# A change to a kernel

A Trainium2 kernel in raw Bass. Each change is traced through the code before it is run; then its result is given, and at the end why.

## The inputs

From the reference program:

~~~python
D_MODEL = 1024
BATCH = 1
SEQ = 1024
DEPTH = 2
DEC_BATCH = 1
DEC_SEQ = 1024
PAST_LEN = 128
N_MIXERS = 2
HEAD_DIM = 64
N_HEADS_A = 16
DILATIONS = ((128, 1), (512, 4), (2048, 16))
N_DIL = len(DILATIONS)
DIL_BLOCK_Q = 64
N_BUCKETS = 32
T5_MAX_DISTANCE = 1024
N_HEADS_B = 16
GRID_W = 64
NA_KH = 8
NA_KW = 16
NA_COL_BLOCK = 16
NA_KEY_COLS = NA_COL_BLOCK + NA_KW
N_GROUPS = 4
EXPERTS_PER_GROUP = 8
N_EXPERTS = N_GROUPS * EXPERTS_PER_GROUP
TOP_K = 2
D_EXPERT = 512
ALPHA = (2 * DEPTH) ** 0.25
BETA = (8 * DEPTH) ** -0.25
N_A_LAYERS = (DEPTH + 1) // 2
N_B_LAYERS = DEPTH // 2
LN_EPS = 1e-5
NEG_INF = -1e30
kernel_name = "hybrid_dilated_neighbourhood_hmoe_encoder"
_drawn_inputs = setup_inputs
def setup_inputs(seed: int = 0) -> dict:
    key = jax.random.key(seed)
    ks = jax.random.split(key, 17)
    f32 = jnp.float32
    def nrm(k, shape, scale):
        return jax.random.normal(k, shape, f32) * scale
    da = N_HEADS_A * HEAD_DIM
    db = N_HEADS_B * HEAD_DIM
    return {
        "x_prompt": nrm(ks[0], (BATCH, SEQ, D_MODEL), 1.0),
        "x_sample": nrm(ks[1], (DEC_BATCH, DEC_SEQ, D_MODEL), 1.0),
        "t5_table": nrm(ks[2], (N_BUCKETS, N_HEADS_A), 0.5),
        "w_qkv_a": nrm(ks[3], (N_A_LAYERS, D_MODEL, N_DIL * 3 * da), D_MODEL ** -0.5),
        "w_o_a": nrm(ks[4], (N_A_LAYERS, da, D_MODEL), BETA * da ** -0.5),
        "w_qkv_b": nrm(ks[5], (N_B_LAYERS, D_MODEL, 3 * db), D_MODEL ** -0.5),
        "w_o_b": nrm(ks[6], (N_B_LAYERS, db, D_MODEL), BETA * db ** -0.5),
        "rpb_b": nrm(ks[7], (N_B_LAYERS, N_HEADS_B, 2 * NA_KH - 1, 2 * NA_KW - 1), 0.5),
        "ln_g": 1.0 + nrm(ks[8], (DEPTH, 2, D_MODEL), 0.02),
        "ln_b": nrm(ks[9], (DEPTH, 2, D_MODEL), 0.02),
        "w_rg": nrm(ks[10], (DEPTH, D_MODEL, N_GROUPS), D_MODEL ** -0.5),
        "b_rg": nrm(ks[11], (DEPTH, N_GROUPS), 0.01),
        "w_re": nrm(ks[12], (DEPTH, D_MODEL, N_EXPERTS), D_MODEL ** -0.5),
        "b_re": nrm(ks[13], (DEPTH, N_EXPERTS), 0.01),
        "w1": nrm(ks[14], (DEPTH, N_EXPERTS, D_MODEL, D_EXPERT), D_MODEL ** -0.5),
        "w3": nrm(ks[15], (DEPTH, N_EXPERTS, D_MODEL, D_EXPERT), D_MODEL ** -0.5),
        "w2": nrm(ks[16], (DEPTH, N_EXPERTS, D_EXPERT, D_MODEL), BETA * D_EXPERT ** -0.5),
    }
def setup_inputs(seed=0):
    import zlib
    import numpy as np
    out = dict(_drawn_inputs(seed))
    spreads = {}
    factors = {'t5_table': 2.685, 'b_rg': 7.175, 'b_re': 6.652}
    for name, (base, spread) in spreads.items():
        noise = np.random.default_rng([zlib.crc32(name.encode()), seed]).standard_normal(out[name].shape)
        drawn = base * np.exp(spread * noise) if base else spread * noise
        out[name] = __import__('jax').numpy.asarray(drawn.astype(out[name].dtype))
    for name, factor in factors.items():
        out[name] = (out[name] * factor).astype(out[name].dtype)
    return out
~~~

## The kernel

This version passes the check below. Parts that the changes do not touch are left out, as marked.

~~~python
from contextlib import ExitStack, contextmanager
import math
import numpy as np
import concourse.bass as bass
from concourse import mybir
F32 = mybir.dt.float32
F32R = mybir.dt.float32r
BF16 = mybir.dt.bfloat16
I32 = mybir.dt.int32
U32 = mybir.dt.uint32
ALU = mybir.AluOpType
ACT = mybir.ActivationFunctionType
AX = mybir.AxisListType
P = 128
D = 1024
# ... lines 16 to 18 left out
TOKENS = N_SEQ * SEQ
TILES = TOKENS // P
SEQ_TILES = SEQ // P
HALF = 512
HEADS = 16
# ... lines 24 to 32 left out
GRID_H = SEQ // GRID_W
NA_KH = 8
NA_KW = 16
N_GROUPS = 4
PER_GROUP = 8
N_EXPERTS = N_GROUPS * PER_GROUP
TOP_K = 2
# ... lines 40 to 46 left out
BLOCKS = (TOKENS * TOP_K - N_EXPERTS) // P + N_EXPERTS
SLOTS = (BLOCKS + 1) * P
MAX_BLOCKS_OF_ONE = TOKENS // P
EXPERT_PIECES = 12
W13_PIECES = 8
W2_PIECES = 4
# ... lines 53 to 90 left out
def grid_tiles():
    out = []
    for i in range(GRID_H // 2):
        lo = min(max(2 * i - NA_KH // 2, 0), GRID_H - NA_KH)
# ... lines 95 to 112 left out
class Scratch:
    def __init__(self, nc):
        def dram(name, shape):
            return nc.dram_tensor(name, shape, F32, kind="Internal").ap()
        self.bias_rows = dram("bias_rows", (HEADS, N_ROW))
        self.bias_a = dram("bias_a", (HEADS, P, B_COLS))
        self.rpb_rows = dram("rpb_rows", (HEADS * (2 * NA_KH - 1), 2 * GRID_W - 1))
        self.rpb_raw = dram("rpb_raw", (HEADS, P, NA_TN * GRID_W))
        self.bias_b = dram("bias_b", (HEADS, P, (NA_TN + IN_TN) * GRID_W))
        self.qT = dram("qT", (N_SEQ * N_DIL, HEADS, 2, HD, SEQ))
        self.kT = dram("kT", (N_SEQ * N_DIL, HEADS, 2, HD, SEQ))
        self.v = dram("v", (N_SEQ * N_DIL, SEQ, D))
        self.o = dram("o", (N_DIL, PAIRS, TOKENS, OROW))
        self.x1 = dram("x1", (TOKENS, D))
        self.x2 = dram("x2", (TOKENS, D))
        self.ys = dram("ys", (SLOTS, D))
# ... lines 129 to 131 left out
    def sem(name):
        taken.append(nc.alloc_semaphore(f"{tag}_{name}"))
        return taken[-1]
# ... lines 135 to 139 left out
def project_qkv(nc, tag, x, w, ident, classes, qT, kT, v, clear=(), bias=None):
    with ExitStack() as ctx:
        def sb(name, shape, dt=F32):
            return ctx.enter_context(nc.sbuf_tensor(f"{tag}_{name}", shape, dt))
        sem = ctx.enter_context(phase_semaphores(nc, tag))
        n_g = len(classes)
        PASSES = SEQ // HALF
        KH = KC // 2
        COLS = HALF // 2
        PRODUCTS = 7
        W_RING, RAW_RING, BANKS, ROWS = 3, 5, 6, 5
# ... lines 151 to 166 left out
        w_hi = sb("w_hi", [P, W_RING, KH, COLS], F32R)
        w_lo = sb("w_lo", [P, W_RING, KH, COLS], F32R)
# ... lines 169 to 173 left out
        x_loaded = [sem(f"x_loaded{i}") for i in range(ROWS)]
# ... lines 175 to 233 left out
        with nc.Block() as block:
# ... lines 235 to 434 left out
            def _(act):
# ... lines 436 to 465 left out
                def finish(p):
# ... lines 467 to 471 left out
                    for u in range(2):
# ... lines 473 to 477 left out
                        low = low_units(n) + 2 * (m - 3) + u
# ... lines 479 to 632 left out
class BiasWork:
    def __init__(self, scratch, rpb, c_edge, c_inner):
        self.scratch, self.rpb, self.c_edge, self.c_inner = scratch, rpb, c_edge, c_inner
def bias_rows(nc, t5_table, c_bucket, stored_rows):
    with ExitStack() as ctx:
        sem = ctx.enter_context(phase_semaphores(nc, "br"))
# ... lines 639 to 664 left out
def dilated_attention(nc, ident, scratch):
# ... lines 666 to 682 left out
    with ExitStack() as ctx:
        def sb(name, shape, dt=F32):
            return ctx.enter_context(nc.sbuf_tensor(f"da_{name}", shape, dt))
        sem = ctx.enter_context(phase_semaphores(nc, "da"))
# ... lines 687 to 708 left out
        summed = sem("summed")
# ... lines 710 to 910 left out
def first(t):
    return isinstance(t, int) and t == 0
def row_broadcast(row):
    return bass.AP(row.tensor, row.offset, [[0, P], [1, row.shape[-1]]])
def merge_and_norm(nc, tag, n_g, x, w_o, gain, shift, w_rg, b_rg, w_re, b_re, ident, logits, scratch):
# ... lines 916 to 921 left out
    with ExitStack() as ctx:
        def sb(name, shape, dt=F32):
            return ctx.enter_context(nc.sbuf_tensor(f"{tag}_{name}", shape, dt))
        def ps(name, shape):
            return ctx.enter_context(nc.psum_tensor(f"{tag}_{name}", shape, F32))
        sem = ctx.enter_context(phase_semaphores(nc, tag))
# ... lines 928 to 932 left out
        gain_sb = sb("gain", [P, D])
        shift_sb = sb("shift", [P, D])
        o_in = sb("o_in", [P, 2, n_g, PAIRS * OROW])
        x_in = sb("x_in", [P, 2, D])
        low = sb("low", [P, HEADS])
        gap, part, mass, weight = (sb(n, [P, n_g, HEADS]) for n in ("gap", "part", "mass", "weight"))
        total = sb("total", [P, HEADS])
# ... lines 940 to 950 left out
        x1 = sb("x1", [P, 2, D])
# ... lines 952 to 959 left out
        x_loaded = [sem(f"x_loaded{i}") for i in range(2)]
# ... lines 961 to 980 left out
        with nc.Block() as block:
# ... lines 982 to 1131 left out
            def _(dve):
# ... lines 1133 to 1137 left out
                def weigh_first(t):
# ... lines 1139 to 1151 left out
                    dve.tensor_tensor(by_branch(gap[:]), by_pair(low[:]).unsqueeze(1).to_broadcast([P, n_g, PAIRS, 2]),
                                      stat(u, 0), ALU.subtract).then_inc(gapped, 1)
                def weigh_rest(t):
# ... lines 1155 to 1158 left out
                    dve.tensor_tensor(by_branch(mass[:]), by_branch(part[:]), stat(u, 1), ALU.mult).then_inc(massed, 1)
# ... lines 1160 to 1163 left out
                    dve.reciprocal(inverse[:], total[:]).then_inc(inverted, 1)
                    dve.wait_ge(inverted, t + 1)
                    dve.tensor_tensor(weight[:], part[:], inverse[:].unsqueeze(1).to_broadcast([P, n_g, HEADS]),
                                      ALU.mult).then_inc(weighted, 1)
# ... lines 1168 to 1182 left out
                def lo(t):
# ... lines 1184 to 1188 left out
                def add_residual(t):
                    dve.wait_ge(x_loaded[t % 2], 16 * (t // 2 + 1))
# ... lines 1191 to 1197 left out
                def measure(t):
                    u = t % 2
                    for h in range(2):
                        dve.wait_ge(added, 2 * t + h + 1)
                        dve.bn_stats(stats[:, h, :], res[:, bass.ts(h, HALF)]).then_inc(halves, 1)
                    dve.wait_ge(halves, 2 * t + 2)
                    dve.sem_inc(stepped, 1)
# ... lines 1205 to 1208 left out
                def centre(t):
                    u = t % 2
                    dve.wait_ge(guessed, t + 1)
                    dve.scalar_tensor_tensor(out=check[:], in0=mean_var[:, u, 1:2], scalar=guess[:, u],
                                             in1=guess[:, u], op0=ALU.mult, op1=ALU.mult).then_inc(checked, 1)
# ... lines 1214 to 1217 left out
                    dve.scalar_tensor_tensor(out=centred[:], in0=res[:], scalar=mean_var[:, u, 0:1], in1=gain_sb[:],
                                             op0=ALU.subtract, op1=ALU.mult).then_inc(gained, 1)
                def finish(t):
                    u = t % 2
                    dve.wait_ge(checked, t + 1)
                    dve.tensor_scalar(fix[:], check[:], -0.5, 1.5, ALU.mult, ALU.add).then_inc(fixed, 1)
                    dve.wait_ge(fixed, t + 1)
                    dve.tensor_tensor(rstd[:], guess[:, u], fix[:], ALU.mult).then_inc(rooted, 1)
# ... lines 1226 to 1230 left out
                    dve.scalar_tensor_tensor(out=x1[:, u], in0=centred[:], scalar=rstd[:], in1=shift_sb[:],
                                             op0=ALU.mult, op1=ALU.add).then_inc(x1_done, 1)
# ... lines 1233 to 1270 left out
class Routing:
    def __init__(self, ctx, nc, tag):
        def sb(name, shape, dt=F32):
            return ctx.enter_context(nc.sbuf_tensor(f"{tag}_{name}", shape, dt))
        self.logits = sb("logits", [P, TILES, N_GROUPS + N_EXPERTS])
        self.gates = sb("gates", [P, TILES, TOP_K])
        self.slots = sb("slots", [P, TILES, TOP_K], U32)
        self.tokens = sb("tokens", [P, BLOCKS + 2], U32)
# ... lines 1279 to 1288 stand in the diff
        self.w2_loaded = [sem(f"w2_loaded{i}") for i in range(W2_PIECES // 2)]
    def load_w13(self, eng, e, side, i):
        w = (self.w1, self.w3)[i // 2][bass.ds(e, 1), (i % 2) * HALF:(i % 2 + 1) * HALF, :]
        at = side * W13_PIECES + 2 * i
        dst = self.w13_raw[:, at:at + 2, :] if isinstance(at, int) else self.w13_raw[:, bass.ds(at, 2), :]
        return eng.dma_start(dst.rearrange("p a (k f) -> p (a k) f", k=2),
                             w.rearrange("a (k p) f -> p (a k) f", p=P))
    def split_first(self, act, pieces):
        for p in pieces:
            if p % 2 == 0:
                act.wait_ge(self.w13_loaded[p // 2], 32)
            act.activation(self.w_hi[:, p, :], self.w13_raw[:, p, :], ACT.Copy)
    def load_w2(self, eng, e, i):
        src = self.w2[bass.ds(e, 1), 2 * i * P:2 * (i + 1) * P, :].rearrange("a (k p) n -> p (a k) n", p=P)
        return eng.dma_start(self.w2_raw[:, 2 * i:2 * i + 2, :], src)
def route_tokens(nc, tag, routing, weights, const, scratch):
    with ExitStack() as ctx:
        def sb(name, shape, dt=F32):
            return ctx.enter_context(nc.sbuf_tensor(f"{tag}_{name}", shape, dt))
        sem = ctx.enter_context(phase_semaphores(nc, tag))
        T, G, N, E, B = TILES, N_GROUPS, PER_GROUP, N_EXPERTS, BLOCKS + 1
# ... lines 1310 to 1320 left out
        in_group, rank, one1, one2, either, base_in, picked = (sb(n, [P, T, N]) for n in (
# ... lines 1322 to 1327 left out
        n_rows, ends, starts, passed = (sb(n, [P, E]) for n in ("n_rows", "ends", "starts", "passed"))
        passed_by = sb("passed_by", [P, 2])
        expert_side = sb("expert_side", [1, 2, B])
        expert, side = expert_side[:, 0], expert_side[:, 1]
        change, used, new, count, fetch, ahead, after, pack = (sb(n, [1, B]) for n in (
            "change", "used", "new", "count", "fetch", "ahead", "after", "pack"))
        term = sb("term", [1, B - 1])
        total = sb("total", [1, 1])
# ... lines 1336 to 1342 left out
        bounded, expert_turned, expert_copied = sem("bounded"), sem("expert_turned"), sem("expert_copied")
# ... lines 1344 to 1357 left out
        with nc.Block() as block:
            @block.sync
            def _(sp):
                loaded = weights.w13_loaded
                for i in range(len(loaded)):
                    sp.sem_inc(loaded[i], 16)
                    weights.load_w13(sp, 0, 0, i).then_inc(loaded[i], 16)
                for i in range(len(loaded)):
                    sp.wait_ge(loaded[i], 32)
                    weights.load_w13(sp, 1, 1, i).then_inc(loaded[i], 16)
            @block.tensor
            def _(pe):
# ... lines 1370 to 1375 left out
                pe.wait_ge(bounded, 1)
# ... lines 1377 to 1386 left out
                done.then_inc(inverted, 1)
            @block.scalar
            def _(act):
                act.wait_ge(shifted, 1)
# ... lines 1391 to 1399 stand in the diff
                                   ).then_inc(tokens_marked, 1)
            @block.gpsimd
            def _(pool):
                steps_done = [0]
                def link(ins):
                    steps_done[0] += 1
                    ins.then_inc(table_chain, 1)
                    pool.wait_ge(table_chain, steps_done[0])
                def put(row, values):
                    link(pool.tensor_copy(routing.table[:, row, :], values))
# ... lines 1410 to 1418 stand in the diff
                link(pool.tensor_tensor(new[:], change[:], used[:], ALU.mult))
                link(pool.tensor_scalar(count[:], expert, 1.0, float(E), ALU.add, ALU.min))
                link(pool.tensor_scalar(fetch[:], count[:], float(E - 2), None, ALU.is_le))
                link(pool.tensor_tensor(fetch[:], fetch[:], new[:], ALU.mult))
                link(pool.tensor_scalar(ahead[:], count[:], 1.0, float(E - 1), ALU.add, ALU.min))
                link(pool.tensor_scalar(after[:], count[:], float(E - 1), None, ALU.min))
# ... lines 1425 to 1429 left out
                put(routing.PACK, pack[:])
                put(routing.SIDE, expert_side[:, 1])
                put(routing.FETCH, fetch[:])
                put(routing.AHEAD, ahead[:])
# ... lines 1434 to 1439 stand in the diff
                def link(ins):
                    steps_done[0] += 1
                    ins.then_inc(chain, 1)
                    dve.wait_ge(chain, steps_done[0])
                def tt(out, a, b, op):
                    link(dve.tensor_tensor(out, a, b, op))
# ... lines 1446 to 1454 left out
                dve.tensor_tensor(g_shift[:], g_log, wide(o["g_max"], G), ALU.subtract).then_inc(shifted, 1)
# ... lines 1456 to 1464 left out
                dve.tensor_tensor(o["gap"], o["max2"], o["max1"], ALU.subtract).then_inc(shifted, 1)
# ... lines 1466 to 1468 left out
                flat = [x[:].rearrange("p e t -> p (e t)") for x in (running, resets, ps_total)]
                link(dve.tensor_tensor_scan(flat[0], flat[1], flat[2], 0.0, ALU.mult, ALU.add))
                link(dve.tensor_scalar(n_rows[:], running[:, :, T - 1], 1.0, P - 1.0, ALU.max, ALU.add))
                link(dve.tensor_copy(rows_u[:], n_rows[:]))
# ... lines 1473 to 1478 stand in the diff
                tt(base[:], ps_less[:], base[:], ALU.add)
                tt(of_group[:], base[:].rearrange("p t (g n) -> p t g n", g=G), by_group(g_one[:]), ALU.mult)
                link(dve.tensor_reduce(base_in[:], of_group[:].rearrange("p t g n -> p t n g"), AX.X, ALU.add))
                for k, which in enumerate((one1, one2)):
                    tt(picked[:], which[:], base_in[:], ALU.mult)
                    link(dve.tensor_reduce(slot[:, :, k], picked[:], AX.X, ALU.add))
                link(dve.tensor_copy(routing.slots[:], slot[:]))
                link(dve.tensor_scalar(slot_bits[:, 0], routing.slots[:], 7, None, ALU.logical_shift_right))
                link(dve.tensor_scalar(slot_bits[:, 1], routing.slots[:], P - 1, None, ALU.bitwise_and))
                link(dve.tensor_copy(block_of[:], slot_bits[:, 0]))
                link(dve.tensor_copy(offset[:], slot_bits[:, 1]))
# ... lines 1490 to 1499 stand in the diff
                                      iota[:].unsqueeze(1).unsqueeze(1).to_broadcast([P, T // PARTS, TOP_K, P]),
                                      offset[:, ts].unsqueeze(3).to_broadcast([P, T // PARTS, TOP_K, P]), ALU.is_equal
                                      ).then_inc(offsets_marked, 1)
                dve.wait_ge(exped, 1)
                link(dve.tensor_reduce(o["g_sum"], g_exp[:], AX.X, ALU.add))
# ... lines 1505 to 1513 left out
def experts(nc, tag, routing, weights, ident, scratch):
    with ExitStack() as ctx:
        def sb(name, shape, dt=F32):
            return ctx.enter_context(nc.sbuf_tensor(f"{tag}_{name}", shape, dt))
        def ps(name, shape):
# ... lines 1519 to 1524 stand in the diff
        w13_raw, w2_raw = weights.w13_raw, weights.w2_raw
        w_hi = weights.w_hi
        w2_high = sb("w2_high", [P, W2_PIECES, D], F32R)
        w_lo = sb("w_lo", [P, EXPERT_PIECES, D], F32R)
        x_row = sb("x_row", [P, D])
# ... lines 1530 to 1541 left out
        w13_loaded, w2_loaded = weights.w13_loaded, weights.w2_loaded
        picked = sem("picked")
        stepped = sem("stepped")
        x_loaded = sem("x_loaded")
        x_turned = sem("x_turned")
        x_hi = sem("x_hi")
        x_lo = sem("x_lo")
        w13_hi = sem("w13_hi")
        w1_lo = sem("w1_lo")
        w3_lo = sem("w3_lo")
        w13_used = sem("w13_used")
        w2_hi = sem("w2_hi")
        w2_lo = sem("w2_lo")
        w2_used = sem("w2_used")
        gated = sem("gated")
        hidden_done = sem("hidden_done")
        h_turned = sem("h_turned")
        h_hi = sem("h_hi")
        h_lo = sem("h_lo")
# ... lines 1561 to 1566 stand in the diff
            return eng.value_load(at, min_val=0, max_val=most)
        class Block:
            def __init__(self, eng, b):
                word = entry(eng, routing.PACK, b, 1024 * N_EXPERTS + 16 * N_EXPERTS + 15)
# ... lines 1571 to 1580 stand in the diff
            @block.sync
            def _(sp):
                def load_w13(e, side, loads_before, lo_before):
                    for i in range(W13_LOADS):
                        sp.wait_ge((w1_lo, w3_lo)[i // 2], lo_before + 2 * (i % 2) + 2)
                        sp.wait_ge(w13_loaded[i], 16 * loads_before + 16)
                        weights.load_w13(sp, e, side, i).then_inc(w13_loaded[i], 16)
# ... lines 1588 to 1593 left out
                    sp.wait_ge(y_done, 2 * b + 4)
                    sp.dma_start(scratch.ys[bass.ds(b * P, P), :], y[:]).then_inc(y_stored, 16)
                def body(b, at):
                    store_y(b - 2)
                    next_w13(b, at.count)
# ... lines 1599 to 1607 stand in the diff
                    sp.wait_ge(w13_loaded[i], 16 * N_EXPERTS + 16)
            @block.tensor
            def _(pe):
                pe.sem_inc(x_turned, 2)
                pe.sem_inc(w13_used, W13_PIECES)
                pe.sem_inc(w2_used, W2_PIECES)
                pe.sem_inc(h_turned, 1)
                def turn_x(b):
                    pe.wait_ge(x_loaded, 16 * b + 16)
# ... lines 1617 to 1622 left out
                def products(out, stationary, moving, k_first, k_last):
                    hi, lo = stationary
# ... lines 1625 to 1628 left out
                def up(b, n):
                    pe.wait_ge(x_lo, 2 * b + 2)
                    pe.wait_ge(hidden_done, b + 1)
                    for p in range(W13_PIECES):
                        pe.wait_ge((w1_lo, w3_lo)[p // W1_PIECES], W1_PIECES * (n + 1) + p % W1_PIECES + 1)
# ... lines 1634 to 1640 left out
                def down(b, n):
                    pe.wait_ge(h_lo, b + 1)
                    pe.wait_ge(y_done, 2 * b + 2)
                    for k in range(FC):
                        pe.wait_ge(w2_lo, W2_PIECES * (n + 1) + k + 1)
# ... lines 1646 to 1662 left out
                def body(b, at):
                    up(b, at.count)
                    turn_x(b + 1)
                    down(b - 1, at.before)
                    turn_h(b)
# ... lines 1668 to 1670 left out
            def split_w13(eng, b, n, side, pieces, part):
                for p in pieces:
                    at = side * W13_PIECES + p
                    raw = w13_raw[:, p, :] if first(b) else w13_raw[:, bass.ds(at, 1), :].rearrange("p a n -> p (a n)")
                    if part == "hi":
                        if p % 2 == 0:
                            eng.wait_ge(w13_loaded[p // 2], 16 * n + 16)
                        eng.wait_ge(w13_used, W13_PIECES * b + p + 1)
                        eng.activation(w_hi[:, p, :], raw, ACT.Copy).then_inc(w13_hi, 1)
                    else:
                        eng.wait_ge(w13_hi, W13_PIECES * n + p + 1)
                        eng.tensor_tensor(w_lo[:, p, :], raw, w_hi[:, p, :].bitcast(F32), ALU.subtract
                                          ).then_inc((w1_lo, w3_lo)[p // W1_PIECES], 1)
            @block.scalar
            def _(act):
                act.sem_inc(w13_hi, 2 * W13_PIECES)
                act.sem_inc(w2_hi, W2_PIECES)
# ... lines 1688 to 1690 left out
                def silu(b):
                    act.wait_ge(w13_used, W13_PIECES * b + W13_PIECES + 4)
                    act.wait_ge(h_turned, b + 1)
                    act.activation(gate[:], ps_gate[:], ACT.Silu).then_inc(gated, 1)
                def x_parts(b):
                    for h in range(2):
                        act.wait_ge(x_turned, 2 * b + h + 3)
                        act.wait_ge(w13_used, W13_PIECES * b + W13_PIECES)
                        act.activation(xT_hi[:, 4 * h:4 * h + 4, :], ps_x[:, h], ACT.Copy).then_inc(x_hi, 1)
                def split_w2(b, n):
                    for k in range(W2_PIECES):
                        if k % 2 == 0:
                            act.wait_ge(w2_loaded[k // 2], 16 * n)
                        act.wait_ge(w2_used, W2_PIECES * b + k + 1)
                        act.activation(w2_high[:, k, :], w2_raw[:, k, :], ACT.Copy).then_inc(w2_hi, 1)
                def h_parts(b):
                    act.wait_ge(h_turned, b + 2)
                    act.wait_ge(w2_used, W2_PIECES * b + W2_PIECES)
# ... lines 1709 to 1719 left out
                def body(b, at):
                    h_parts(b - 1)
                    block_of(b, at)
# ... lines 1723 to 1725 left out
            def _(dve):
                dve.sem_inc(y_done, 2)
                dve.sem_inc(w1_lo, 2 * W1_PIECES)
                dve.sem_inc(w2_lo, 2 * W2_PIECES)
                dve.sem_inc(hidden_done, 1)
                def multiply(b):
                    dve.wait_ge(gated, b + 1)
                    dve.wait_ge(w13_used, W13_PIECES * b + 2 * W13_PIECES)
                    dve.tensor_tensor(gate[:], gate[:], ps_up[:], ALU.mult).then_inc(hidden_done, 1)
# ... lines 1735 to 1740 left out
                def outputs(b):
                    dve.wait_ge(y_stored, 16 * b + 16)
                    dve.wait_ge(w2_used, W2_PIECES * b + 2 * W2_PIECES)
                    for h in range(2):
                        dve.tensor_copy(y[:, bass.ts(h, HALF)], ps_y[:, h, :]).then_inc(y_done, 1)
                def h_parts(b):
                    dve.wait_ge(h_hi, b + 1)
                    dve.tensor_tensor(hT_lo[:], ps_h[:], hT_hi[:].bitcast(F32), ALU.subtract).then_inc(h_lo, 1)
                def split_w2(b, n):
                    for k in range(W2_PIECES):
                        p = W13_PIECES + k
                        dve.wait_ge(w2_hi, W2_PIECES * n + k + 1)
                        dve.tensor_tensor(w_lo[:, p, :], w2_raw[:, k, :], w2_high[:, k, :].bitcast(F32), ALU.subtract
                                          ).then_inc(w2_lo, 1)
                def block_of(b, at):
                    with dve.If(at.next_new > 0):
                        split_w13(dve, b + 1, at.count + at.next_new, at.next_side, range(W1_PIECES), "lo")
                    multiply(b)
                    x_parts(b + 1)
                    with dve.If(at.new > 0):
                        split_w2(b, at.count)
# ... lines 1762 to 1767 stand in the diff
                    block_of(b, at)
                    outputs(b - 1)
                    h_parts(b)
                over_blocks(dve, body)
                outputs(used_blocks(dve) - 1)
            @block.gpsimd
# ... lines 1774 to 1779 stand in the diff
                    pool.wait_ge(picked, b + 1)
                    pool.sem_inc(stepped, 1)
                    pool.indirect_dma_start(out=x_row[:], out_offset=None, in_=scratch.x1,
                                            in_offset=bass.IndirectOffsetOnAxis(ap=column[:, 0:1], axis=0)
                                            ).then_inc(x_loaded, 16)
                def next_w2(b, n):
                    after = entry(pool, routing.AFTER, b, N_EXPERTS - 1)
                    for i in range(W2_LOADS):
                        pool.wait_ge(w2_lo, W2_PIECES * (n + 1) + 2 * i + 2)
                        weights.load_w2(pool, after, i).then_inc(w2_loaded[i], 16)
                def body(b, at):
                    with pool.If(at.next_new > 0):
                        split_w13(pool, b + 1, at.count + at.next_new, at.next_side, range(W1_PIECES, W13_PIECES), "lo")
                    gather_x(b + 2)
                    with pool.If(at.new > 0):
# ... lines 1795 to 1801 stand in the diff
                pool.wait_ge(x_loaded, 16 * used_blocks(pool) + 32)
# ... lines 1803 to 1809 stand in the diff
        def sb(name, shape, dt=F32):
            return ctx.enter_context(nc.sbuf_tensor(f"{tag}_{name}", shape, dt))
# ... lines 1812 to 1818 stand in the diff
        stats = sb("stats", [P, 2, 6])
        mean_var = sb("mean_var", [P, 2, 2])
        power = sb("power", [P, 1])
        guess = sb("guess", [P, 2, 1])
        check, fix, rstd = (sb(n, [P, 1]) for n in ("check", "fix", "rstd"))
        centred = sb("centred", [P, D])
# ... lines 1825 to 1831 stand in the diff
        weighted = sem("weighted")
        summed = sem("summed")
        halves = sem("halves")
        aggregated = sem("aggregated")
        var_done = sem("var_done")
# ... lines 1837 to 1839 left out
        rooted = sem("rooted")
        gained = sem("gained")
        done_rows = sem("done_rows")
        stepped = sem("stepped")
        stored = [sem(f"stored{i}") for i in range(2)]
# ... lines 1845 to 1857 stand in the diff
                def gather(t):
                    if t >= RING:
                        pool.wait_ge(summed, 2 * (t - RING) + 2)
                    for k in range(TOP_K):
                        pool.indirect_dma_start(out=y_in[:, t % RING, k, :], out_offset=None, in_=scratch.ys,
                                                in_offset=bass.IndirectOffsetOnAxis(
                                                    ap=routing.slots[:, t, k:k + 1], axis=0)
                                                ).then_inc(gathered[t % RING], 16)
# ... lines 1866 to 1874 left out
            def _(act):
                act.activation(alphas[:], ident[:], ACT.Copy, scale=ALPHA).then_inc(alphas_done, 1)
                def weigh(t):
                    if t >= 2:
                        act.wait_ge(summed, 2 * (t - 2) + 2)
# ... lines 1880 to 1890 left out
                for i in range(2):
                    act.wait_ge(stored[i], 16 * (TILES // 2))
            @block.tensor
            def _(pe):
                pe.wait_ge(alphas_done, 1)
# ... lines 1896 to 1904 stand in the diff
                    for h in range(2):
                        for k in range(TOP_K):
                            done = pe.matmul(ps_r[:, t % SETS, h, :], weights[:, t % 2, k, :],
                                             y_in[:, t % RING, k, bass.ts(h, HALF)], start=False, stop=(k == TOP_K - 1))
                        done.then_inc(summed, 1)
            @block.vector
            def _(dve):
                def measure(t):
                    u = t % 2
                    for h in range(2):
                        dve.wait_ge(summed, 2 * t + h + 1)
                        dve.bn_stats(stats[:, h, :], ps_r[:, t % SETS, h, :]).then_inc(halves, 1)
                    dve.wait_ge(halves, 2 * t + 2)
                    dve.sem_inc(stepped, 1)
# ... lines 1919 to 1922 left out
                def normalise(t):
                    u = t % 2
                    dve.wait_ge(guessed, t + 1)
                    dve.scalar_tensor_tensor(out=check[:], in0=mean_var[:, u, 1:2], scalar=guess[:, u],
                                             in1=guess[:, u], op0=ALU.mult, op1=ALU.mult).then_inc(checked, 1)
                    if t >= 1:
                        dve.wait_ge(done_rows, t)
                    dve.scalar_tensor_tensor(out=centred[:], in0=ps_r[:, t % SETS].rearrange("p h n -> p (h n)"),
                                             scalar=mean_var[:, u, 0:1], in1=gain_sb[:], op0=ALU.subtract,
                                             op1=ALU.mult).then_inc(gained, 1)
                    dve.wait_ge(checked, t + 1)
                    dve.tensor_scalar(fix[:], check[:], -0.5, 1.5, ALU.mult, ALU.add).then_inc(fixed, 1)
                    dve.wait_ge(fixed, t + 1)
                    dve.tensor_tensor(rstd[:], guess[:, u], fix[:], ALU.mult).then_inc(rooted, 1)
# ... lines 1937 to 1940 left out
                    dve.scalar_tensor_tensor(out=x2[:, u], in0=centred[:], scalar=rstd[:], in1=shift_sb[:],
                                             op0=ALU.mult, op1=ALU.add).then_inc(done_rows, 1)
                dve.wait_ge(const_loaded, 32)
# ... lines 1944 to 1948 left out
def grid_attention(nc, ident, scratch):
# ... lines 1950 to 1958 left out
    with ExitStack() as ctx:
        def sb(name, shape, dt=F32):
            return ctx.enter_context(nc.sbuf_tensor(f"ga_{name}", shape, dt))
        sem = ctx.enter_context(phase_semaphores(nc, "ga"))
# ... lines 1963 to 1983 left out
        summed = sem("summed")
# ... lines 1985 to 1989 left out
        with nc.Block() as block:
# ... lines 1991 to 2000 left out
            def _(sp):
# ... lines 2002 to 2006 left out
                for u in range(len(units)):
                    hp, s = units[u]
                    if u >= 2:
                        sp.wait_ge(summed, (u - 1) * JOBS)
# ... lines 2011 to 2025 left out
            def _(pe):
# ... lines 2027 to 2053 left out
                def outputs(j):
# ... lines 2055 to 2067 left out
                    done.then_inc(summed, 1)
# ... lines 2069 to 2078 left out
            def _(dve):
                dve.memset(q_top[HD:P, :, 0, :], 0.0).then_inc(q_zeroed, 1)
                dve.memset(q_top[0:HD, :, 1, :], 0.0).then_inc(q_zeroed, 1)
                def add_bias(j):
# ... lines 2083 to 2091 left out
                    dve.sem_inc(stepped, 1)
# ... lines 2093 to 2097 left out
                def place(j):
                    u, i, head, c0, n, col = work[j]
                    dve.wait_ge(summed, j + 1)
# ... lines 2101 to 2109 left out
            def _(act):
# ... lines 2111 to 2122 left out
                def copy(j):
                    u, i, head, c0, n, col = work[j]
                    if j >= 2:
                        act.wait_ge(summed, j - 1)
# ... lines 2127 to 2140 left out
class Constants:
    def __init__(self, ctx, nc, ident):
        def sb(name, shape, dt=F32):
            return ctx.enter_context(nc.sbuf_tensor(f"const_{name}", shape, dt))
        self.ident = ident
        self.iota = sb("iota", [P, P])
        self.token = sb("token", [P, TILES])
        self.raw = sb("raw", [P, P])
        self.less = sb("less", [P, P], F32R)
        self.ones = sb("ones", [P, P], F32R)
        self.ones_row = sb("ones_row", [P, N_EXPERTS])
        self.first_row = sb("first_row", [P, 1])
        self.turns = sb("turns", [P, N_EXPERTS])
def load_constants(nc, const, c_ident, c_iota, c_token, c_less, c_first_row, c_turns):
    loaded, filled = nc.alloc_semaphore("const_loaded"), nc.alloc_semaphore("const_filled")
    with nc.Block() as block:
        @block.sync
        def _(sp):
            sp.dma_start(const.raw[:], c_less).then_inc(loaded, 16)
            sp.dma_start(const.ident[:], c_ident).then_inc(loaded, 16)
            sp.dma_start(const.iota[:], c_iota).then_inc(loaded, 16)
            sp.dma_start(const.token[:], c_token).then_inc(loaded, 16)
            sp.dma_start(const.first_row[:], c_first_row).then_inc(loaded, 16)
            sp.dma_start(const.turns[:], c_turns).then_inc(loaded, 16)
# ... lines 2165 to 2171 left out
        def _(dve):
            dve.memset(const.ones_row[:], 1.0).then_inc(filled, 1)
def build(nc, a, y):
    scratch = Scratch(nc)
    with nc.sbuf_tensor("ident", [P, P], F32) as ident, ExitStack() as kept:
        const = Constants(kept, nc, ident)
        load_constants(nc, const, a["c_ident"], a["c_iota"], a["c_token"], a["c_less"], a["c_first_row"],
                       a["c_turns"])
        def finish_layer(tag, layer, n_g, x, w_o, out):
            with ExitStack() as ctx:
                routing = Routing(ctx, nc, tag)
                merge_and_norm(nc, f"{tag}_mn", n_g, x, w_o, a["ln_g"][layer, 0], a["ln_b"][layer, 0],
# ... lines 2184 to 2193 stand in the diff
                    clear=(scratch.ys,), bias=bias)
        dilated_attention(nc, ident, scratch)
        finish_layer("a", 0, N_DIL, a["x"], a["w_o_a"][0], scratch.x2)
        project_qkv(nc, "qb", scratch.x2, a["w_qkv_b"][0], ident, (1,), scratch.qT, scratch.kT, scratch.v)
        grid_attention(nc, ident, scratch)
        finish_layer("b", 1, 1, scratch.x2, a["w_o_b"][0], y)
def kernel(x_prompt, x_sample, t5_table, w_qkv_a, w_o_a, w_qkv_b, w_o_b, rpb_b, ln_g, ln_b,
# ... lines 2201 to 2203 left out
    arrays = dict(
        x=np.concatenate([np.asarray(x_prompt)[0], np.asarray(x_sample)[0]]),
        t5_table=t5_table, w_qkv_a=w_qkv_a, w_o_a=w_o_a, w_qkv_b=w_qkv_b, w_o_b=w_o_b, rpb_b=rpb_b, ln_g=ln_g,
        ln_b=ln_b, w_rg=w_rg, b_rg=b_rg, w_re=w_re, b_re=b_re, w1=w1, w3=w3, w2=w2, **small_constants())
# ... lines 2208 to 2215 left out
~~~

## The check

Each version is built for the chip and then run in the instruction-level simulator with its race detector on. The run must end, and the outputs must be finite and agree with the reference within bounds. A version can fail by a data race, a semaphore race, a deadlock, NaN or inf, wrong values, a read of memory that it has not written, or a refusal by the build. The simulator fills memory that was never written with NaN and refuses most reads of bytes that still belong to an earlier tile.

## Change 1, to the kernel above

~~~diff
--- before.py
+++ after.py
@@ -1279,10 +1279,10 @@
         self.table = sb("table", [1, 6, BLOCKS + 1], I32)
         (self.PACK, self.TOTAL, self.SIDE, self.FETCH, self.AHEAD, self.AFTER) = range(6)
 class ExpertWeights:
-    def __init__(self, ctx, nc, tag, w1, w3, w2):
+    def __init__(self, lasting, ctx, nc, tag, w1, w3, w2):
         sem = ctx.enter_context(phase_semaphores(nc, f"{tag}_raw"))
         self.w1, self.w3, self.w2 = w1, w3, w2
-        self.w13_raw = ctx.enter_context(nc.sbuf_tensor(f"{tag}_w13_raw", [P, 2 * W13_PIECES, D], F32))
+        self.w13_raw = lasting.enter_context(nc.sbuf_tensor(f"{tag}_w13_raw", [P, 2 * W13_PIECES, D], F32))
         self.w2_raw = ctx.enter_context(nc.sbuf_tensor(f"{tag}_w2_raw", [P, W2_PIECES, D], F32))
         self.w_hi = ctx.enter_context(nc.sbuf_tensor(f"{tag}_w_hi", [P, W13_PIECES, D], F32R))
         self.w13_loaded = [sem(f"w13_loaded{i}") for i in range(W13_PIECES // 2)]
@@ -1391,9 +1391,10 @@
                 act.activation(g_exp[:], g_shift[:], ACT.Exp).then_inc(exped, 1)
                 act.wait_ge(shifted, 2)
                 act.activation(one["gap_exp"][:], one["gap"][:], ACT.Exp).then_inc(exped, 1)
-                weights.split_first(act, range(W13_PIECES))
+                weights.split_first(act, range(W13_PIECES - 2))
                 act.wait_ge(expert_turned, 1)
                 act.activation(expert_side[:], ps_expert[:], ACT.Copy).then_inc(expert_copied, 1)
+                weights.split_first(act, range(W13_PIECES - 2, W13_PIECES))
                 act.wait_ge(blocks_marked, 1)
                 for t in range(T):
                     act.activation(token_at[:, t], at_block[:, t], ACT.Copy, scale=token[:, t:t + 1]
@@ -1410,9 +1411,6 @@
                 link(pool.memset(routing.table[:], 0))
                 link(pool.memset(change[:, 0:1], 1.0))
                 link(pool.memset(pack[:], 0.0))
-                pool.wait_ge(weights.w13_loaded[W13_PIECES // 2 - 1], 32)
-                for i in range(W2_PIECES // 2):
-                    weights.load_w2(pool, 0, i).then_inc(weights.w2_loaded[i], 16)
                 pool.wait_ge(expert_copied, 1)
                 link(pool.tensor_scalar(used[:], expert, float(E), None, ALU.is_lt))
                 link(pool.tensor_tensor(change[:, 1:B], expert_side[:, 0, 1:B], expert_side[:, 0, 0:B - 1], ALU.subtract))
@@ -1434,6 +1432,9 @@
                 put(routing.AFTER, after[:])
                 link(pool.tensor_scalar(total[:], ends[0:1, E - 1:E], 1.0 / P, None, ALU.mult))
                 link(pool.tensor_copy(routing.table[:, routing.TOTAL, 0:1], total[:]))
+                pool.wait_ge(weights.w13_loaded[W13_PIECES // 2 - 1], 32)
+                for i in range(W2_PIECES // 2):
+                    weights.load_w2(pool, 0, i).then_inc(weights.w2_loaded[i], 16)
             @block.vector
             def _(dve):
                 steps_done = [0]
@@ -1473,6 +1474,10 @@
                 link(dve.tensor_scalar(rows_u[:], rows_u[:], 8191 - (P - 1), None, ALU.bitwise_and))
                 link(dve.tensor_copy(n_rows[:], rows_u[:]))
                 link(dve.tensor_tensor_scan(ends[:], const.ones_row[:], n_rows[:], 0.0, ALU.mult, ALU.add))
+                tt(passed[:], ends[:], const.first_row[:].to_broadcast([P, E]), ALU.is_le)
+                link(dve.tensor_reduce(passed_by[:, 0:1], passed[:], AX.X, ALU.add))
+                tt(passed[:], passed[:], const.turns[:], ALU.mult)
+                dve.tensor_reduce(passed_by[:, 1:2], passed[:], AX.X, ALU.add).then_inc(bounded, 1)
                 tt(starts[:], ends[:], n_rows[:], ALU.subtract)
                 tt(base[:], running[:].rearrange("p e t -> p t e"), over_tiles(starts[:]), ALU.add)
                 dve.wait_ge(counted, 2)
@@ -1490,10 +1495,6 @@
                 dve.tensor_tensor(at_block[:], iota[:, 0:B].unsqueeze(1).unsqueeze(1).to_broadcast([P, T, TOP_K, B]),
                                   block_of[:].unsqueeze(3).to_broadcast([P, T, TOP_K, B]), ALU.is_equal
                                   ).then_inc(blocks_marked, 1)
-                tt(passed[:], ends[:], const.first_row[:].to_broadcast([P, E]), ALU.is_le)
-                link(dve.tensor_reduce(passed_by[:, 0:1], passed[:], AX.X, ALU.add))
-                tt(passed[:], passed[:], const.turns[:], ALU.mult)
-                dve.tensor_reduce(passed_by[:, 1:2], passed[:], AX.X, ALU.add).then_inc(bounded, 1)
                 for h in range(PARTS):
                     ts = bass.ts(h, T // PARTS)
                     dve.tensor_tensor(at_offset[:, ts],
@@ -1519,6 +1520,7 @@
             return ctx.enter_context(nc.psum_tensor(f"{tag}_{name}", shape, F32))
         sem = ctx.enter_context(phase_semaphores(nc, tag))
         FC = D_EXPERT // P
+        CHUNK = 11
         W13_LOADS = W13_PIECES // 2
         W1_PIECES = W13_PIECES // 2
         W2_LOADS = W2_PIECES // 2
@@ -1561,6 +1563,7 @@
         y_done = sem("y_done")
         y_stored = sem("y_stored")
         all_stored = sem("all_stored")
+        rows_loaded = sem("rows_loaded")
         table = routing.table
         def entry(eng, row, b, most):
             at = table[0:1, row, b:b + 1] if isinstance(b, int) else table[0:1, row, bass.ds(b, 1)]
@@ -1571,10 +1574,14 @@
                 self.used, self.new, self.next_new = word & 1, (word >> 1) & 1, (word >> 2) & 1
                 self.next_side, self.count, self.before = (word >> 3) & 1, (word >> 4) & 63, word >> 10
         def over_blocks(eng, body, start=1):
+            with eng.Fori(start, N_EXPERTS) as b:
+                body(b, Block(eng, b))
             total = used_blocks(eng)
-            with eng.Fori(start, BLOCKS) as b:
-                with eng.If(total > b):
-                    body(b, Block(eng, b))
+            for low in range(N_EXPERTS, BLOCKS, CHUNK):
+                with eng.If(total > low):
+                    with eng.Fori(low, min(low + CHUNK, BLOCKS)) as b:
+                        with eng.If(total > b):
+                            body(b, Block(eng, b))
         def used_blocks(eng):
             return eng.value_load(table[0:1, routing.TOTAL, 0:1], min_val=N_EXPERTS, max_val=BLOCKS)
         with nc.Block() as block:
@@ -1599,9 +1606,17 @@
                 sp.sem_inc(y_stored, 16)
                 next_w13(1, Block(sp, 1).count)
                 over_blocks(sp, body, 2)
+                def load_rows(tiles):
+                    for t in tiles:
+                        sp.dma_start(w13_raw[:, t, :], scratch.x1[bass.ts(t, P), :]).then_inc(rows_loaded, 16)
                 total = used_blocks(sp)
+                sp.wait_ge(w1_lo, W1_PIECES * (N_EXPERTS + 2))
+                sp.wait_ge(w3_lo, W1_PIECES * (N_EXPERTS + 2))
+                load_rows(range(10))
                 store_y(total - 2)
+                load_rows(range(10, TILES))
                 store_y(total - 1)
+                sp.wait_ge(rows_loaded, 16 * TILES)
                 sp.wait_ge(y_stored, 16 * total + 16)
                 sp.sem_inc(all_stored, 1)
                 for i in range(W13_LOADS):
@@ -1762,6 +1777,7 @@
                 at = Block(dve, 0)
                 split_w13(dve, 0, at.count, 0, range(W1_PIECES), "lo")
                 x_parts(0)
+                split_w13(dve, 0, at.count, 0, range(W1_PIECES, W13_PIECES), "lo")
                 block_of(0, at)
                 h_parts(0)
                 def body(b, at):
@@ -1774,6 +1790,12 @@
             def _(pool):
                 pool.sem_inc(w3_lo, 2 * W1_PIECES)
                 def gather_x(b):
+                    if first(b):
+                        pool.indirect_dma_start(out=x_row[:], out_offset=None, in_=scratch.x1,
+                                                in_offset=bass.IndirectOffsetOnAxis(ap=routing.tokens[:, 0:1], axis=0)
+                                                ).then_inc(x_loaded, 16)
+                        pool.sem_inc(picked, 1)
+                        return
                     pool.wait_ge(x_turned, 2 * b + 2)
                     src = routing.tokens[:, b:b + 1] if isinstance(b, int) else routing.tokens[:, bass.ds(b, 1)]
                     pool.tensor_copy(column[:], src).then_inc(picked, 1)
@@ -1795,7 +1817,6 @@
                         next_w2(b, at.count)
                 gather_x(0)
                 at = Block(pool, 0)
-                split_w13(pool, 0, at.count, 0, range(W1_PIECES, W13_PIECES), "lo")
                 gather_x(1)
                 body(0, at)
                 over_blocks(pool, body)
@@ -1803,7 +1824,7 @@
                 pool.sem_inc(stepped, 1)
                 for i in range(W2_LOADS):
                     pool.wait_ge(w2_loaded[i], 16 * (N_EXPERTS + 1))
-def sum_and_norm(nc, tag, routing, gain, shift, ident, out, scratch):
+def sum_and_norm(nc, tag, routing, x1, gain, shift, ident, out, scratch):
     RING = 8
     SETS = 4
     with ExitStack() as ctx:
@@ -1812,7 +1833,6 @@
         sem = ctx.enter_context(phase_semaphores(nc, tag))
         gain_sb = sb("gain", [P, D])
         shift_sb = sb("shift", [P, D])
-        x1 = sb("x1", [P, RING, D])
         y_in = sb("y_in", [P, RING, TOP_K, D])
         alphas = sb("alphas", [P, P])
         weights = sb("weights", [P, 2, TOP_K, P])
@@ -1825,7 +1845,6 @@
         x2 = sb("x2", [P, 2, D])
         ps_r = ctx.enter_context(nc.psum_tensor(f"{tag}_ps_r", [P, SETS, 2, HALF], F32))
         const_loaded = sem("const_loaded")
-        x1_loaded = [sem(f"x1_loaded{i}") for i in range(RING)]
         gathered = [sem(f"gathered{i}") for i in range(RING)]
         ready = sem("ready")
         alphas_done = sem("alphas_done")
@@ -1845,13 +1864,8 @@
         with nc.Block() as block:
             @block.sync
             def _(sp):
-                for t in range(TILES):
-                    if t >= RING:
-                        sp.wait_ge(summed, 2 * (t - RING) + 2)
-                    sp.dma_start(x1[:, t % RING, :], scratch.x1[bass.ts(t, P), :]).then_inc(x1_loaded[t % RING], 16)
-                    if t == 1:
-                        sp.dma_start(gain_sb[:], row_broadcast(gain)).then_inc(const_loaded, 16)
-                        sp.dma_start(shift_sb[:], row_broadcast(shift)).then_inc(const_loaded, 16)
+                sp.dma_start(gain_sb[:], row_broadcast(gain)).then_inc(const_loaded, 16)
+                sp.dma_start(shift_sb[:], row_broadcast(shift)).then_inc(const_loaded, 16)
             @block.gpsimd
             def _(pool):
                 pool.memset(power[:], -0.5).then_inc(ready, 1)
@@ -1896,9 +1910,8 @@
                 for t in range(TILES):
                     if t >= SETS:
                         pe.wait_ge(gained, t - SETS + 1)
-                    pe.wait_ge(x1_loaded[t % RING], 16 * (t // RING + 1))
                     for h in range(2):
-                        pe.matmul(ps_r[:, t % SETS, h, :], alphas[:], x1[:, t % RING, bass.ts(h, HALF)],
+                        pe.matmul(ps_r[:, t % SETS, h, :], alphas[:], x1[:, t, bass.ts(h, HALF)],
                                   start=True, stop=False)
                     pe.wait_ge(weighted, 2 * t + 2)
                     pe.wait_ge(gathered[t % RING], 16 * TOP_K * (t // RING + 1))
@@ -2184,10 +2197,10 @@
                                a["w_rg"][layer], a["b_rg"][layer], a["w_re"][layer], a["b_re"][layer],
                                ident, routing.logits, scratch)
                 with ExitStack() as held:
-                    weights = ExpertWeights(held, nc, f"{tag}_ex", a["w1"][layer], a["w3"][layer], a["w2"][layer])
+                    weights = ExpertWeights(ctx, held, nc, f"{tag}_ex", a["w1"][layer], a["w3"][layer], a["w2"][layer])
                     route_tokens(nc, f"{tag}_rt", routing, weights, const, scratch)
                     experts(nc, f"{tag}_ex", routing, weights, ident, scratch)
-                sum_and_norm(nc, f"{tag}_sn", routing, a["ln_g"][layer, 1], a["ln_b"][layer, 1], ident, out, scratch)
+                sum_and_norm(nc, f"{tag}_sn", routing, weights.w13_raw, a["ln_g"][layer, 1], a["ln_b"][layer, 1], ident, out, scratch)
         bias = BiasWork(scratch, a["rpb_b"][0], a["c_edge"], a["c_inner"])
         bias_rows(nc, a["t5_table"], a["c_bucket"], scratch.bias_rows)
         project_qkv(nc, "qa", a["x"], a["w_qkv_a"][0], ident, TOKEN_CLASSES, scratch.qT, scratch.kT, scratch.v,
~~~

### Trace

1. Hunks in order.
 - `ExpertWeights`: `w13_raw` moves to the stack `lasting`.
 - Scalar routing: `split_first` cut into pieces 0-5 and 6-7 around the `expert_side` copy.
 - Pool routing: the w2 loads move to the end.
 - Vector routing: the `passed`/`bounded` group moves up.
 - `experts`: `CHUNK = 11`, semaphore `rows_loaded`, `over_blocks` in pieces.
 - Sync tail: `load_rows` fills `w13_raw` with x1 rows.
 - Block 0's w3 low split moves from pool to dve; `gather_x(0)` uses `routing.tokens` directly.
 - `sum_and_norm`: takes `x1` as an argument; its ring and `x1_loaded` go.

2. Lifetime and space. `w13_raw` is `[P, 16, D]` F32, 64 KiB per partition. It is entered before `w2_raw` and `w_hi`, so the `held` stack frees only what lies above it. In `sum_and_norm` it replaces a 32 KiB ring; `y_in` is 64 KiB and `gain`, `shift`, `x2`, `centred` add 20 KiB, well below the roughly 208 KiB usable that the Trainium skill's SBUF page gives. `TILES` is 2048/128 = 16, so `w13_raw[:, t, :]` fits for t = 0..15.

3. Does the early scalar copy deadlock? Scalar waits for `expert_turned`, PE for `bounded`, which dve now raises right after `ends`. `ends` is linked and `first_row`, `turns` are constants. The last reduce is unlinked, but no later printed line rewrites `passed` or `passed_by`. Scalar still copies `ps_expert` before it makes `token_at`. The PSUM layout and some PE lines are left out; the printed waits show no cycle.

4. w2 loads at the end of pool routing: `w13_loaded[3]` must reach 32. Sync adds 16 and then the first DMA's 16; the second DMA starts only after 32. The wait cannot be met by part of the second load. The act side later waits on `w2_loaded`, so the later issue costs time only.

5. `over_blocks`: `BLOCKS` = 4064//128 + 32 = 63. The first loop covers up to 31. Every expert has at least one block because `n_rows` is at least 128 after rounding, so `total >= 32` and the unconditional bodies are all used. Chunks are 32-42, 43-53, 54-62, each inner trip still guarded by `total > b`. Sync starts at 2 and reaches the same end.

6. `load_rows` overwrites all 16 pieces. Can a weight load or split still touch them? `w1_lo` starts at 8 and gains 4 per expert: 8 + 4*32 = 136 = 4*(32+2), the value waited for, and likewise `w3_lo`. A low split follows the high split of its piece through `w13_hi`, and that follows the DMA. At 136 every load has landed and every read is done. The rows are finished by `rows_loaded >= 256`, 16 DMAs of 16. For a cycle: dve's last low split needs only stores several blocks back, already issued by `body`. This closes.

7. `gather_x(0)`: the offsets come from `routing.tokens`, written in the earlier routing phase. `picked` gains 1 by `sem_inc`; `gather_x(1)` adds its own and waits for 2, all from pool. `x_row` is rewritten only after `x_turned >= 4`. It closes.

8. `sum_and_norm`: PE reads `x1[:, t, ...]`, written under `w13_raw` and waited for before the experts phase ends. `const_loaded` gets 16 + 16 and is waited for at 32. Closed.

9. Block 0's w3 split. `w3_lo` formerly had one incrementing engine, pool: 8 at the start and then each low split in queue order. Now dve adds pieces 4..7 of block 0, and pool adds all later ones. Is pool's initial 8 ordered with dve? `x_parts(0)` stands before the new split on dve; by the printed waits it depends on the gathered row, which pool issues after the `sem_inc`. Ordered.

10. Is pool's next group ordered after dve's? Take block 1 holding a new expert (about 128 rows per expert on average, so common). PE's `up(0)` with n = 1 waits `w3_lo` for 9, 10, 11, 12 for pieces 4, 5, 6, 7. Pool's `body(0)` starts with `split_w13(pool, 1, ..., range(W1_PIECES, W13_PIECES), "lo")`, n = 2. Its piece 4 waits `w13_hi >= 8*2 + 4 + 1` = 21. Act's high split of that piece waits `w13_used >= 8*1 + 4 + 1` = 13, which PE reaches after piece 4 of block 0.

11. PE piece 4 needs `w3_lo` at 9: pool's 8 and one increment from dve. Nothing in that chain includes dve's piece 5. So with dve at 9, pool's piece 4 of expert 1 can raise it to 10, and PE's wait for piece 5 is met without `w_lo[:, 5]` being written. The sync wait before it reloads raw pieces 4-5 has the form `w3_lo, lo_before + 2` and leans on the same count.

12. Is there another edge from dve's pieces 5..7 to pool? `gather_x(1)` needs `x_turned >= 4`, from `turn_x(0)`; that happens before `up(0)`. Pool's `w13_hi` comes from act. Act's `block_of` is left out; if it placed the high splits after `x_parts(1)`, whose wait is `w13_used >= 16`, all eight PE pieces would come first and the gap would close. The printed `split_w13` has per-piece `w13_used` waits, and no printed edge supplies that order.

13. In time, dve normally finishes piece 5 while PE, act and pool work through piece 4, so values would probably be right. The ordering is nevertheless not expressed: two engines increment one counter and an intermediate wait can be met by either. Steps 2-8 close. The expected failure is a semaphore race on `w3_lo`, possible wherever block 1 begins a new expert; the hidden scalar order is the remaining doubt.

Verdict before the run: it fails with a semaphore race (chance of passing: 36 in 100).

### Result

The version failed with a semaphore race.

~~~text
SemaphoreRace: Pool (I-38705) increments semaphore 116:a_ex_w3_lo from 12 to 13 and is not ordered after SP (I-34936)'s wait for it >= 10, which can be met by DVE (I-37889) (incremented it to 10) and also by this update: on hardware the wait may pass after either.
~~~

## Trying a fix

Steps 10 and 11 found this fault. SP's wait for 10 on `a_ex_w3_lo` needs DVE's piece 5 of block 0; Pool's update from 12 to 13 is its piece 4 of the next expert, ordered after neither. Pool has to wait for DVE's four increments, count 12, before `body(0, at)`.

~~~diff
--- before.py
+++ after.py
@@ -1819,4 +1819,5 @@
                 at = Block(pool, 0)
                 gather_x(1)
+                pool.wait_ge(w3_lo, 3 * W1_PIECES)
                 body(0, at)
                 over_blocks(pool, body)
~~~

Pool adds 8, DVE adds 4, and Pool adds nothing more until it sees 12. Its later updates then follow every increment that the waits for 9 to 12 count. The new wait needs only DVE's block 0 splits, which depend through `x_parts(0)` on a row that Pool has already gathered, so no cycle shows. What remains is a second fault hidden by this one, in left-out lines or in the reused `w13_raw`. Chance of passing: 82 in 100.

The patched version passed the check.

The run confirms that one wait on Pool is enough for the check; the patched version was not run on a chip. It cures the fault, since count 12 needs all four DVE increments. It gives up the overlap of Pool's next w3 split with them, and what follows in `body(0, at)` queues behind the wait. That DVE's splits depend through `x_parts(0)` on the gathered row was a guess at left-out lines.

## Why change 1 failed

For a wait for at least a count, an increment that it did not count is safe when ordered after the wait, or after the increments that the wait counted; it races when ordered after neither and the wait can be met by it in place of one that it counted. Before the change Pool made every `w3_lo` increment in its own queue order, so each later one followed those counted.

On a chip, an early pass would let the reload overwrite raw data that DVE still reads, which needs Pool's piece 4 before DVE's piece 5. The check found no order that excludes this; whether the timing ever allows it is unclear.

The trace in hindsight. The forecast before the run was right. Step 11 decided it: two engines raise `w3_lo`, and the reload "leans on the same count". Its numbers recount correctly. Step 12 left one doubt, scalar's hidden order. Had `x_parts(1)` come before the high splits, Pool's update would have followed DVE's four increments and SP's wait would have been safe too; the reported race shows that the checker found no such order. Step 9 leaned on DVE's unprinted `x_parts`. The patched version passed with everything of steps 2 to 8 in place, so the check finds no fault there.

To carry over. When part of a counter's increments moves to another engine, list every waiter on intermediate values, DMA reload waits included, and check that each increment the wait did not count, by either engine, is ordered after that wait or after the increments it counted; for the old engine's later increments, a wait by the old engine for the new engine's last increment supplies the second.
